# A change to a kernel

A Trainium2 kernel in raw Bass. Each change is traced through the code before it is run; then its result is given, and at the end why.

## The inputs

From the reference program:

~~~python
D_MODEL = 1024
BATCH = 1
SEQ = 512
DEPTH = 2
GRID_W = 64
CTX_LEN = 256
N_EVEN = (DEPTH + 1) // 2
N_ODD = DEPTH // 2
EPS = 1e-6
ML_HEADS = 4
ML_DK = 64
ML_DV = 128
ML_CHUNK = 64
SC_WIDTH = D_MODEL // 2
CONV_K = 3
HYB_SIZES = (ML_HEADS * ML_DK, ML_HEADS * ML_DK, ML_HEADS * ML_DV, ML_HEADS * ML_DV, 4 * ML_HEADS, SC_WIDTH, SC_WIDTH, SC_WIDTH)
HYB_IN = sum(HYB_SIZES)
HYB_OUT = ML_HEADS * ML_DV + SC_WIDTH
ATT_HEADS = 16
KV_HEADS = 4
HEAD_DIM = 64
ATT_IN = (ATT_HEADS + 2 * KV_HEADS) * HEAD_DIM
Q_BLOCK = 128
ROPE_THETA = 10000.0
MLP_HIDDEN = 4 * D_MODEL
DEPTH_2 = 1
CHUNK = 64
N_MEM = 256
SB_HEADS = 8
SB_HEAD_DIM = 64
SB_WIDTH = SB_HEADS * SB_HEAD_DIM
SB_BLOCK = 128
CONV_CH = 256
CONV_WIDTH = 31
SSM_CH = 256
SSM_GROUP = 16
SSM_GROUPS = SSM_CH // SSM_GROUP
SSM_STATE = 64
MIX_WIDTH = SB_WIDTH + CONV_CH + SSM_CH
IN_PROJ = 3 * SB_WIDTH + 2 * CONV_CH + SSM_CH
XA_HEADS = 4
XA_HEAD_DIM = D_MODEL // XA_HEADS
XA_WIDTH = XA_HEADS * XA_HEAD_DIM
def setup_inputs(seed=0):
    out = dict(first_inputs(seed))
    for name, value in second_inputs(seed + 1).items():
        if name != "x":
            out[name + "_2"] = value
    return out
def setup_inputs(seed=0):
    import zlib
    import numpy as np
    out = dict(_drawn_inputs(seed))
    spreads = {}
    factors = {'mlstm_norm_g': 6.261,
     'q_norm_g': 8.0,
     'k_norm_g': 8.0,
     'norm_mix_g_2': 6.666,
     'sb_q_norm_g_2': 8.0,
     'sb_k_norm_g_2': 8.0,
     'conv_dw_b_2': 7.826,
     'conv_ln_g_2': 8.0,
     'conv_ln_b_2': 8.0,
     'ssm_lam_re_2': 8.0,
     'ssm_lam_im_2': 3.111,
     'ssm_log_dt_2': 4.075,
     'ssm_b_re_2': 4.426,
     'ssm_b_im_2': 4.128,
     'ssm_c_re_2': 4.698,
     'ssm_c_im_2': 4.089,
     'branch_norm_g_2': 7.237,
     'norm_xa_g_2': 8.0,
     'norm_mem_g_2': 8.0,
     'xa_q_norm_g_2': 8.0,
     'xa_k_norm_g_2': 8.0,
     'norm_ffn_g_2': 8.0}
    for name, (base, spread) in spreads.items():
        noise = np.random.default_rng([zlib.crc32(name.encode()), seed]).standard_normal(out[name].shape)
        drawn = base * np.exp(spread * noise) if base else spread * noise
        out[name] = __import__('jax').numpy.asarray(drawn.astype(out[name].dtype))
    for name, factor in factors.items():
        out[name] = (out[name] * factor).astype(out[name].dtype)
    return out
~~~

## The kernel

This version passes the check below. Parts that the changes do not touch are left out, as marked.

~~~python
from contextlib import ExitStack
import numpy as np
import concourse.bass as bass
from concourse import mybir
F32 = mybir.dt.float32
F32R = mybir.dt.float32r
ALU = mybir.AluOpType
ACT = mybir.ActivationFunctionType
AX = mybir.AxisListType
P = 128
D = 1024
KC = D // P
NCTX = 256
NX = 512
NT = NCTX + NX
EPS = 1e-6
REG = {"c": (0, NCTX), "x": (NCTX, NT)}
BIG = 1e30
ML_HEADS, ML_DV = 4, 128
HID_CHUNKS = 8
MLP_QUARTERS = 4
ATT_HEADS, KV_HEADS, HEAD_DIM = 16, 4, 64
# ... lines 23 to 25 left out
RING = 4
# ... lines 27 to 30 left out
ADA_CHUNKS = 48
ADA_FIRST = 16
ADA_PE = 8
C_ONE, C_ID, C_BLK, C_MF, C_MB, C_TRI, C_NEG, C_MS = range(8)
N_CONST = 8
SWAP = [(i + 16) % 32 for i in range(32)]
# ... lines 37 to 43 left out
PC = column_numbers([("ada_b", 96), ("n1g", 16), ("n2g", 16), ("conv_w", 12), ("mn_g", 4), ("gate_b", 4),
# ... lines 45 to 69 left out
T_OUT1 = first("out1")
# ... lines 71 to 74 left out
def block_program(nc, wstream, adastream, xin, mem, cvec, pcols, consts, ropes, ssm_b, ssm_c, small, out):
    stack = ExitStack()
    with stack:
        sems = {}
        def S(name):
            if name not in sems:
                sems[name] = stack.enter_context(nc.semaphore(name))
            return sems[name]
        base = nc.sbuf_base + (-nc.sbuf_base) % 64
        at = [base]
        def sb(name, shape, dt=F32, offset=None):
            size = 4 * int(np.prod(shape[1:]))
            if offset is None:
                offset = at[0]
                at[0] += size + (-size) % 32
            assert offset + size <= nc.sbuf_usable_end, (name, offset, size)
            return nc.alloc_sbuf_tensor_at(name, shape, dt, offset=offset)
        X = sb("X", [P, KC, NT])
# ... lines 93 to 98 left out
        ada_at = at[0]
# ... lines 100 to 105 left out
        MODQ = sb("MODQ", [P, 24])
# ... lines 107 to 128 left out
        def const(i, rows=P, cols=P):
            return CST[0:rows, i, 0:cols]
        def pc(col, n=1, rows=P):
            return PCT[0:rows, col:col + n]
        def H(k):
            return (HA if k < 4 else HB)[:, k % 4]
# ... lines 135 to 142 left out
        def of_norm(n, step, value):
# ... lines 144 to 146 left out
            elif step in ("scaled", "hi", "lo"):
# ... lines 148 to 152 left out
            return sum(count(x) for x in order[:order.index(n)]) + value
# ... lines 154 to 208 left out
        CS = sb("CS", [P, 2, NX], offset=ada_at)
# ... lines 210 to 213 left out
        KH = sb("KH", [P, 2, NT], F32R, offset=arena + 63488)
        KL = sb("KL", [P, 2, NT], F32R, offset=cb_at)
        KA = sb("KA", [P, 2, NT], offset=cb_at)
        VH = sb("VH", [P, 6, KV_HEADS, P], F32R, offset=arena + 45056)
        VL = sb("VL", [P, 6, 256], F32R, offset=arena + 57344)
        VA = sb("VA", [P, 6, 256], offset=arena + 57344)
        R2 = sb("R2", [P, 2, NX], offset=ada_at + 4096)
        HT = sb("HT", [P, NX], offset=arena + 69632)
        def hsq(j, n):
            return X[:, 2 * (j % 2):2 * (j % 2) + n // NCTX, 0:NCTX]
        def hr(j, n):
# ... lines 225 to 237 stand in the diff
        RC = sb("RC", [P, NX], offset=cb_at + 6144)
        RD = sb("RD", [64, NX], offset=arena + 69632)
        SM = sb("SM", [P, ATT_HEADS * 4], F32R, offset=arena + 71680)
        IDR = sb("IDR", [P, P], F32R, offset=arena + 71936)
        def key_row(kv, kb):
            s = 3 * kv + kb // 2
            return H(s // 2)[:, s % 2, kb % 2 * P:(kb % 2 + 1) * P]
        def kv_of(n):
            return 2 * (n // 8) + n % 2
        def halves(x):
            return x.rearrange("p (a b) -> p a b", a=2)
        HJOBS = [(1 + c, r, KA[:, c, REG[r][0]:REG[r][1]], PC["kg"], r == "x") for c in range(2) for r in "xc"]
        HJOBS += [(3 + c, "x", QA[:, c, :], PC["qg"], True) for c in range(8)]
        HSPLIT = [(KH[:, c, REG[r][0]:REG[r][1]], KL[:, c, REG[r][0]:REG[r][1]]) for c in range(2) for r in "xc"]
# ... lines 252 to 257 stand in the diff
        VM = sb("VM", [P, 2, D], offset=arena + 8192)
        QS = sb("QS", [P, 4, NX], offset=arena + 16384)
        KS = sb("KS", [P, 4, NX], offset=arena + 24576)
        VS = sb("VS", [P, 4, NX], offset=arena + 32768)
        UU = sb("UU", [P, 2, NX], offset=arena + 40960)
        CY = sb("CY", [P, 2, NX], offset=arena + 45056)
# ... lines 264 to 321 left out
        SECOND = [any(b == ML_STEPS[i][1] for i in range(n)) for n, (_, b) in enumerate(ML_STEPS)]
# ... lines 323 to 339 left out
        def _(sp):
            def load(dst, src, name):
                sp.dma_start(dst, src).then_inc(S(name), 16)
            def ada(i, q=0, stride=0):
                if not isinstance(q, int) or i >= ADA_FIRST + ADA_RING:
                    sp.wait_ge(S("ada_done"), 2 * stride * q + 2 * (i - ADA_PE - ADA_RING + 1))
                load(ADA[:, i % ADA_RING, :], adastream[q * stride + i], f"ada_in{i % ADA_RING}")
            def weights(t, q=0):
                if t >= RAW_RING or not isinstance(q, int):
                    sp.wait_ge(S("w_lo"), q * 16 + t - RAW_RING + 1)
                load(RAW[:, t % RAW_RING, :], wstream[q * 16 + t], f"w_in{t % RAW_RING}")
# ... lines 351 to 353 left out
            for k in range(KC):
                load(X[:, k, :], xin[:, k, :], f"x_in{k // 2}")
# ... lines 356 to 358 left out
            for t in range(RING):
                weights(t)
            t = RING
            n_ada = ADA_FIRST
            for _ in range(32):
                weights(t)
# ... lines 365 to 367 left out
            with sp.Fori(0, MLP_QUARTERS) as q:
                for j in range(16):
                    weights(t + j, q)
                    if j < 6:
                        ada(n_ada + j, q, 12)
                    elif 8 <= j < 14:
                        ada(n_ada + j - 2, q, 12)
            t += 64
            sp.wait_ge(S("ada_done"), 2 * (2 * ADA_CHUNKS - ADA_PE))
            load(CS[:, :, :], ropes, "ropes_in")
            def stretch(t, end):
                if (end - t) // 16 > 0:
                    with sp.Fori(0, (end - t) // 16) as q:
                        for j in range(16):
                            weights(t + j, q)
# ... lines 383 to 400 stand in the diff
                sp.wait_ge(S("hn_low"), 4 + c + 1)
                if n >= 3:
                    sp.wait_ge(S("att_scores"), 6 * (n - 2))
# ... lines 404 to 409 stand in the diff
            load(SMALL[:, :], small, "small_in")
            stretch(T_OUT1 + 8, T_U2 + 8)
            sp.wait_ge(S("norm_scaled"), of_norm("2m", "scaled", KC))
            load(X[:, :, 0:NCTX], ssm_b, "b_in")
            stretch(T_U2 + 8, T_OUT2 + RING)
            sp.wait_ge(S("tile_done"), T_OUT2)
            load(CC[:, :, :, :], ssm_c, "c2_in")
            stretch(T_OUT2 + RING, LAST_TILE)
            for m in range(KC):
                sp.wait_ge(S("x_new"), of_norm("2c", "x_new", m + 1))
                sp.dma_start(out[:, m, :], X[:, m, NCTX:NT]).then_inc(S("out_done"), 16)
            sp.wait_ge(S("out_done"), 16 * KC)
        @block.gpsimd
        def _(pool):
            def low(t, q=0):
                pool.wait_ge(S("w_hi"), q * 4 + t + 1)
                for half in (slice(0, TILE // 2), slice(TILE // 2, TILE)):
                    a = pool.tensor_tensor(HL[:, t % RING, 1, half], RAW[:, t % RAW_RING, half],
                                           HL[:, t % RING, 0, half].bitcast(F32), ALU.subtract)
# ... lines 429 to 438 left out
            pool.wait_ge(S("act_once"), ACT_ONCE["cols_read"])
            pool.wait_ge(S("tile_done"), 25)
            for n in range(N_ML):
                if WITH_STATE[n]:
                    d, b = ML_STEPS[n]
                    if n >= 2:
                        pool.wait_ge(S("state_sums"), states_until(n - 1))
                    pool.tensor_tensor(KW[:, n % 2, :, :], KTOK[:, b, :, :],
                                       EK[:, b, d, :].unsqueeze(2).to_broadcast([P, ML_HEADS, 64]),
                                       ALU.mult).then_inc(S("k_weighted"), 1)
            for j, i in enumerate(CONV_ORDER):
                pool.wait_ge(S("conv_hi"), j + 1)
# ... lines 451 to 457 stand in the diff
            lows(T_OUT1 + AHEAD, T_TURNS)
            linked = [0]
            def link(ins):
                linked[0] += 1
                ins.then_inc(S("pool_link"), 1)
                pool.wait_ge(S("pool_link"), linked[0])
            def tt(out, a, b, op):
                return pool.tensor_tensor(out, a, b, op)
            def turn_products(wide):
                wc = prm(R_W7C).unsqueeze(2).to_broadcast([P, KC, wide])
                ws = prm(R_W7S).unsqueeze(2).to_broadcast([P, KC, wide])
# ... lines 469 to 473 left out
            def turn_sums(wide):
                c1, s1 = TC[:, :, wide:2 * wide], TS_[:, :, wide:2 * wide]
                tt(c1, c1, PX[:, 0, :, 0:wide], ALU.subtract)
# ... lines 477 to 480 left out
                tt(prm(R_W7C), prm(R_T0), prm(R_T1), ALU.subtract)
                link(tt(prm(R_W7S), prm(R_T2), prm(R_T2), ALU.add))
            pool.wait_ge(S("dve_once"), ONCE["prm_ready"])
            pool.wait_ge(S("att_low"), ATT_HEADS // 2)
# ... lines 485 to 497 left out
        def _(pe):
# ... lines 499 to 505 left out
            def banks_free(t, q, wide=False):
# ... lines 507 to 511 left out
                for e in "AV":
# ... lines 513 to 515 left out
                    elif need and seen.get(e, 0) < need:
                        pe.wait_ge(S("free_" + e), need)
                        seen[e] = need
            def gemm(t, regions, src, q=0, nk=KC, ready=None):
                pe.wait_ge(S("w_lo"), q * per["T"] + t + 1)
                banks_free(t, q)
                w = HL[:, t % RING]
# ... lines 523 to 532 left out
            def gemm_pair(t, regions, src, q=0, nk=KC, ready=None, order=None):
# ... lines 534 to 536 left out
                for k in order:
                    ready(k)
                    a = src(k)
                    for tt in (t, t + 1):
                        if k == order[0] and tt > t:
                            banks_free(tt, q)
                        for wp, ap in ((0, 0), (0, 1), (1, 0)):
                            for bk, lo, hi in parts(tt % 2, regions):
                                mm = pe.matmul(PS[:, bk, 0:hi - lo], HL[:, tt % RING, wp, k * P:(k + 1) * P], a[:, ap, lo:hi],
# ... lines 546 to 562 left out
            def wide_product(t, k, kk, width, b, bk):
                for wp, ap in ((0, 0), (0, 1), (1, 0)):
                    mm = pe.matmul(PS[:, bk, 0:width], H(k)[:, ap, b * P:(b + 1) * P],
                                   HL[:, t % RING, wp, kk * width:(kk + 1) * width],
# ... lines 567 to 590 left out
            def keep_clock(n, bk=4):
                for _ in range(n):
                    pe.matmul(PS[:, bk, 0:NCTX], const(C_ONE), CST[:, 0:2, :].rearrange("p n m -> p (n m)"), start=True, stop=True)
# ... lines 594 to 624 left out
            def mlp(layer, t0, regions):
                nid = f"{layer}b"
                def quarter(q, t):
                    gemm_pair(t, regions, H, ready=lambda k: pe.wait_ge(S("norm_lo"), of_norm(nid, "lo", k + 1)))
# ... lines 629 to 647 left out
            def row_turns():
# ... lines 649 to 653 left out
                pe.wait_ge(S("act_once"), ACT_ONCE["rho_rows"])
# ... lines 655 to 661 left out
            def mlstm():
                def decay_and_scores(n):
# ... lines 664 to 666 left out
                    dst = PS[:, 0, :]
# ... lines 668 to 677 left out
                    if n >= 2:
                        if n > 2:
                            pe.wait_ge(S("q_weighted"), n - 2)
                        if n == 3:
                            pe.wait_ge(S("act_once"), ACT_ONCE["sel_set"])
# ... lines 683 to 690 left out
                def sums(n):
# ... lines 692 to 697 left out
                    for c in range(2):
                        dst = PS[:, 4 + c, 0:2 * (ML_DV + 1)]
                        if n >= 2:
                            pe.matmul(dst, QW[:, n % 2, c, :], STATE[d][:, c, :], start=True, stop=True)
                        for i in range(2):
                            o = slice(i * (ML_DV + 1), (i + 1) * (ML_DV + 1))
                            mm = pe.matmul(dst[:, o], DT[:, n % 2, 2 * c + i, :], V1[:, b, 2 * c + i, :], start=(n < 2),
# ... lines 705 to 716 left out
                def turn(i):
                    b = ML_STEPS[DONE[i]][1]
                    pe.wait_ge(S("h_norm"), i + 1)
                    if TURN_BANK[i] in TURN_BANK[:i]:
                        pe.wait_ge(S("h_out"), i - TURN_BANK[:i][::-1].index(TURN_BANK[i]))
                    for h in range(ML_HEADS):
                        mm = pe.transpose(PS[:, TURN_BANK[i], h * P:(h + 1) * P], HS[:, b, h, :], const(C_ID))
                    mm.then_inc(S("h_turn"), 1)
                pe.wait_ge(S("act_once"), ACT_ONCE["mask_set"])
                pe.wait_ge(S("gate_rows"), 6)
                pe.wait_ge(S("act_once"), ACT_ONCE["k_tok"])
                pe.wait_ge(S("act_once"), ACT_ONCE["cols_read"])
                pe.wait_ge(S("free_V"), freed_by["V"][25])
                pe.wait_ge(S("free_A"), freed_by["A"][25])
                for s in range(N_ML + 1):
# ... lines 732 to 735 left out
                    if s - 3 in DONE:
                        turn(DONE.index(s - 3))
# ... lines 738 to 740 left out
            for v in range(2):
                for k in range(KC):
                    mm = pe.matmul(PS[:, 2 * v + k // 4, k % 4 * P:(k % 4 + 1) * P],
                                   CV[:, k, v:v + 1].to_broadcast([P, P]), const(C_ID), start=True, stop=True)
# ... lines 745 to 754 left out
            gemm_pair(t, "cx", H, ready=ready)
            for i in range(2, 5):
                gemm(t + i, "cx", H)
# ... lines 758 to 760 left out
            for i in range(16):
                gemm(t, "cx", H)
# ... lines 763 to 769 left out
            def mix0_ready(k):
# ... lines 771 to 776 left out
                else:
                    pe.wait_ge(S("conv_lo"), CONV_ORDER.index(k - 4) + 1)
            gemm_pair(t, "cx", H, ready=mix0_ready, order=[4 + i for i in CONV_ORDER[:2]] + [0, 1, 2, 3] + [4 + i for i in CONV_ORDER[2:]])
            for j in range(2, 8):
                gemm(t + j, "cx", H)
# ... lines 782 to 788 left out
            def head_sum(j):
                lo, hi = REG[HJOBS[j][1]]
# ... lines 791 to 793 left out
                if j >= 2:
                    pe.wait_ge(S("hn_scaled"), j - 1)
                pe.matmul(spans(PS[:, 5 + 2 * (j % 2), 0:hi - lo]), const(C_BLK), hsq(j, hi - lo),
                          start=True, stop=True).then_inc(S("hn_sum"), 1)
            for i in range(1, SLOTS + 1):
                if i < SLOTS:
                    gemm(t, ["c", "x"] if i < 3 else "x", H)
                    t += 1
# ... lines 802 to 808 stand in the diff
            def rows_read(v):
                if v >= 0 and v % 5 == 4:
                    pe.wait_ge(S("att_shift"), v // 5 + 1)
                elif v >= 0:
                    pe.wait_ge(S("att_max"), 4 * (v // 5) + v % 5 + 1)
            def att_rows(n, b):
# ... lines 815 to 822 left out
            def att_turn(n):
                pe.wait_ge(S("att_max"), 4 * n + 4)
                for b in range(4):
                    mm = pe.matmul(PS[0:1, 2 * (n % 2), b * P:(b + 1) * P], SM[:, 4 * n + b:4 * n + b + 1],
                                   IDR[:, :], start=True, stop=True)
                mm.then_inc(S("att_turn"), 1)
            def att_scores(n, kb):
                g, kv = 6 * n + kb, kv_of(n)
                if g >= 2:
                    pe.wait_ge(S("att_exp"), g - 1)
                dst = PS[:, 4 + g % 2, :]
                pe.matmul(dst, KHL[:, kv, kb * P:(kb + 1) * P], QB[:, n % 3, :], start=True, stop=False)
                if kb == 0:
                    pe.wait_ge(S("att_shift"), n + 1)
                pe.matmul(dst, key_row(kv, kb), QC[:, n % 3, :], start=False, stop=True).then_inc(S("att_scores"), 1)
            def att_values(g):
                n, kb = g // 6, g % 6
                kv = kv_of(n)
                high, rest, _ = PROBS[g % 3]
                if kb == 0 and n >= 2:
                    pe.wait_ge(S("att_out"), n - 1)
                dst = halves(PS[:, 6 + n % 2, :])
                pe.wait_ge(S("att_ph"), g + 1)
                pe.matmul(dst, VH[:, kb, kv, :], high, start=(kb == 0), stop=False)
                pe.matmul(halves(PS[0:64, 6 + n % 2, :]), VL[:, kb, 64 * kv:64 * kv + 64], high,
                          start=False, stop=(kb == 5), skip_group_check=True)
                pe.wait_ge(S("att_prob"), g + 1)
                pe.matmul(dst, VH[:, kb, kv, :], rest, start=False, stop=(kb == 5)).then_inc(S("att_values"), 1)
# ... lines 851 to 855 left out
            for g in range(6 * ATT_HEADS):
                n, kb = g // 6, g % 6
                att_scores(n, kb)
                if g >= 3:
                    att_values(g - 3)
                if kb < 2 and n + 1 < ATT_HEADS:
                    att_rows(n + 1, kb + 2)
                if kb == 2 and n + 1 < ATT_HEADS:
                    att_turn(n + 1)
                if kb >= 4 and n + 2 < ATT_HEADS:
                    att_rows(n + 2, kb - 4)
            for g in range(6 * ATT_HEADS - 3, 6 * ATT_HEADS):
                att_values(g)
            gemm_pair(t, "x", H, ready=lambda k: pe.wait_ge(S("att_low"), k + 1))
            for j in range(2, 8):
                gemm(t + j, "x", H)
# ... lines 872 to 874 left out
            def head_sums(hd, j):
# ... lines 876 to 880 left out
                for i in range(len(parts)):
                    mm = pe.matmul(PS[:, 5 + 2 * (j % 2), 0:n], const(m), hd.sq[:, (hd.first_square[j] + i) % 2, 0:n],
# ... lines 883 to 887 left out
            gemm_pair(t, "x", H, ready=ready)
            for i in range(2, 6):
                gemm(t + i, "x", H)
            t += 6
            def conv_sum(i):
                pe.wait_ge(S("cv_in"), i + 1)
                for c in range(2):
                    mm = pe.matmul(PS[:, 6, :], const(C_ONE), (CY if i == 0 else CH)[:, c, 0:NX],
# ... lines 896 to 906 left out
            for i in range(SLOTS2 + 1):
# ... lines 908 to 910 left out
                elif i < 17:
                    gemm(t, "c" if i > 8 else "x", H)
                    t += 1
                elif i < 19:
                    gemm_banks(t, 4, range(2), (0, 1) if i == 17 else (2, 3))
                    t += 4
                for j, job in enumerate(HEADS2.jobs):
                    if job[0] == i - 1:
# ... lines 919 to 946 left out
            for g in range(4):
# ... lines 948 to 950 left out
                for i in range(4):
                    c, part = 4 * (g % 2) + i, g // 2
# ... lines 953 to 1016 left out
            def mix_ready(m):
# ... lines 1018 to 1021 left out
                pe.wait_ge(S("mix_lo"), MIX_ORDER.index(m) + 1)
# ... lines 1023 to 1070 left out
            gemm_pair(t, "x", H, ready=lambda k: pe.wait_ge(S("xa_low"), k + 1))
# ... lines 1072 to 1076 left out
            def group(t, n, before):
                gemm_pair(t, "x", H, ready=lambda k: pe.wait_ge(S("norm_lo"), of_norm("2c", "lo", k + 1)))
# ... lines 1079 to 1088 left out
        def _(act):
            def high(t, q=0):
# ... lines 1091 to 1093 left out
                if t >= RING or not isinstance(q, int):
                    act.wait_ge(S("tile_done"), q * per["T"] + t - RING + 1)
                act.activation(HL[:, t % RING, 0, :], RAW[:, t % RAW_RING, :], ACT.Copy).then_inc(S("w_hi"), 1)
# ... lines 1097 to 1099 left out
            def evac(t, regions, dst, func=ACT.Copy, scale=1.0, sem="free_A"):
# ... lines 1101 to 1104 left out
            def square(n, k, lo, hi, sem, value):
# ... lines 1106 to 1108 left out
                act.activation(SQ[:, k % 2, lo:hi], X[:, k, lo:hi], ACT.Square).then_inc(S("norm_sq"), 1)
# ... lines 1110 to 1171 left out
            act.activation(CB[:, :, :], PS[:, 0:4, :].rearrange("p (v b) n -> p v (b n)", v=2),
                           ACT.Copy).then_inc(S("c_rows_read"), 1)
# ... lines 1174 to 1187 left out
            for i in range(4):
# ... lines 1189 to 1198 left out
                if i == 2:
                    act.wait_ge(S("gate_rows"), 2)
                    act.activation(A8[0:36, :], RA[:, :], ACT.Copy).then_inc(S("row_hi"), 1)
                if i == 3:
                    act.wait_ge(S("dve_once"), ONCE["v_ones"])
                    for j, (b, bk) in enumerate(((2, 2), (3, 3), (0, 0), (1, 1), (4, 5), (5, 6))):
# ... lines 1205 to 1208 left out
                        a = act.activation(V1[:, b, :, 0:ML_DV], by_head(PS[:, bk, :]), ACT.Copy)
                    a.then_inc(S("free_V"), 4)
            for i in range(4):
# ... lines 1212 to 1217 left out
                if i == 0:
                    act.wait_ge(S("gate_rows"), 3)
                    act.activation(RHOW[:, :], RHOW[:, :], ACT.Exp).then_inc(S("act_once"), 1)
                    act.wait_ge(S("pe_once"), PE_ONCE["k_turn"])
                    for j in range(3):
                        a = act.activation(KTOK[:, 2 * j:2 * j + 2, :, :].rearrange("p b h n -> p (b h n)"), PS[:, 4 + j, :], ACT.Copy)
                    a.then_inc(S("act_once"), 1)
                if i == 1:
# ... lines 1226 to 1229 left out
                    act.activation(RHO[:, :, :, :], PS[:, 7, 96:120].rearrange("p (d c b) -> p d c b", d=2, c=2),
                                   ACT.Copy).then_inc(S("act_once"), 1)
                    act.wait_ge(S("gate_rows"), 4)
                    act.activation(M8[0:36, :], RM[:, :], ACT.Copy).then_inc(S("row_hi"), 1)
                    act.activation(RA[:, :], RA[:, :], ACT.Exp).then_inc(S("act_once"), 1)
                if i == 2:
                    act.wait_ge(S("gate_rows"), 5)
                    act.wait_ge(S("act_once"), ACT_ONCE["row_exp"])
                    act.activation(E8[0:36, :], RA[:, :], ACT.Copy).then_inc(S("row_hi"), 1)
                if i == 3:
                    act.wait_ge(S("gate_rows"), 6)
                    act.activation(NIDR[:, :], const(C_ID), ACT.Copy, scale=-1.0)
                    act.activation(SEL[0][:, :, :], T8[0:100, 0, :].unsqueeze(2).to_broadcast([100, ML_HEADS, 64]), ACT.Copy)
                    for d in range(2):
                        a = act.activation(MASKR[:, d, :], const(C_MF if d == 0 else C_MB), ACT.Copy)
                    a.then_inc(S("act_once"), 1)
# ... lines 1246 to 1254 left out
            def first_half(n):
                d, b = ML_STEPS[n]
                act.wait_ge(S("inverse"), n + 1)
                for h in range(ML_HEADS):
                    a = act.activation(HS[:, b, h, :], numerators()[:, h // 2, h % 2, 0:ML_DV], ACT.Copy,
# ... lines 1260 to 1275 left out
            def high_h(i):
                b = ML_STEPS[DONE[i]][1]
                act.wait_ge(S("h_out"), i + 1)
                act.activation(HA[:, :, 0, tok(b)], HS[:, b, :, :], ACT.Copy).then_inc(S("h_hi"), 1)
            def high_conv(i):
                act.activation(HB[:, i, 0, :], CO[:, i, :], ACT.Copy).then_inc(S("conv_hi"), 1)
            act.wait_ge(S("tile_done"), 25)
            for s in range(N_ML + 3):
                if s < N_ML:
                    decays(s)
                if s == 0:
                    act.activation(SEL[1][:, :, :], T8[0:100, 1, :].unsqueeze(2).to_broadcast([100, ML_HEADS, 64]),
                                   ACT.Copy).then_inc(S("act_once"), 1)
# ... lines 1289 to 1295 left out
                if s - 1 in DONE:
                    squares(DONE.index(s - 1))
                if s - 3 in DONE:
                    high_h(DONE.index(s - 3))
# ... lines 1300 to 1316 left out
            def head_rsqrt(j):
                lo, hi = REG[HJOBS[j][1]]
                act.wait_ge(S("hn_sum"), j + 1)
                if j >= 2:
                    act.wait_ge(S("hn_scaled"), j - 1)
# ... lines 1322 to 1324 left out
                act.activation(r, r, ACT.Exp, scale=-0.5).then_inc(S("hn_rsqrt"), 1)
                act.wait_ge(S("hn_rsqrt"), 3 * j + 2)
                act.activation(spans(R2[:, j % 2, 0:hi - lo]), r, ACT.Square).then_inc(S("hn_rsqrt"), 1)
            def values_high():
                act.wait_ge(S("free_V"), freed_by["V"][T_OUT1 - 10])
                act.activation(VH[:, :, :, 64:P], const(C_ONE)[:, 0:64].unsqueeze(1).unsqueeze(1).to_broadcast([P, 6, KV_HEADS, 64]),
# ... lines 1331 to 1344 stand in the diff
                        if slot != i:
                            continue
                        src = bank(t % 2, r)
                        if j >= 2:
                            act.wait_ge(S("hn_sum"), j - 1)
                        act.activation(dst, src, ACT.Copy, scale=pc(g))
                        a = act.activation(hsq(j, dst.shape[-1]), spans(src), ACT.Square)
                        a.then_inc(S("hn_square"), 1)
                    act.wait_ge(S("hn_square"), sum(x[0] <= i for x in HJOBS))
                    act.sem_inc(S("free_A"), 1)
                    t += 1
                for j, job in enumerate(HJOBS):
                    if job[0] == i - 1:
# ... lines 1358 to 1369 stand in the diff
                if g >= 3:
                    act.wait_ge(S("att_values"), g - 2)
                act.activation(full, halves(PS[:, 4 + g % 2, :]), ACT.Exp, scale=HEAD_DIM ** -0.5).then_inc(S("att_exp"), 1)
                act.wait_ge(S("att_exp"), g + 1)
                act.activation(high, full, ACT.Copy).then_inc(S("att_ph"), 1)
            def att_high(c):
                act.wait_ge(S("att_out"), 2 * c + 2)
                act.activation(H(c)[:, 0, NCTX:NT], RC[:, :], ACT.Copy).then_inc(S("att_high"), 1)
# ... lines 1378 to 1385 stand in the diff
            for i in range(8):
                tile(t)
                square("1b", i, NCTX, NT, "x_new", of_norm("1a", "x_new", i + 1))
                t += 1
            norm_root("1b", "cx")
            norm("1b", "x", shift((1, 3)))
            mlp(1, t, "x", "2a")
            t += 64
            def head_evac(hd, t, s, reg="x"):
                j = max(i for i in range(len(hd.jobs)) if hd.first_square[i] <= s)
                _, parts, n, _, _ = hd.jobs[j]
                dst, g = parts[s - hd.first_square[j]]
# ... lines 1398 to 1401 left out
                act.activation(dst, bank(t % 2, reg), ACT.Copy, scale=pc(g))
# ... lines 1403 to 1416 left out
            for i in range(2):
                tile(t)
                act.activation(UU[:, i, :], bank(t % 2, "x"), ACT.Copy).then_inc(S("free_A"), 1)
# ... lines 1420 to 1427 left out
            for i in range(SLOTS2 + 1):
# ... lines 1429 to 1432 left out
                elif i < SLOTS2:
# ... lines 1434 to 1436 left out
                for j, job in enumerate(HEADS2.jobs):
                    if job[0] == i - 1:
# ... lines 1439 to 1458 left out
            for g in range(4):
                act.wait_ge(S("bt_done"), g + 1)
                act.activation(BT[:, g // 2, 4 * (g % 2):4 * (g % 2) + 4, :],
                               PS[:, 4 + g % 2, :].rearrange("p (c n) -> p c n", n=P), ACT.Copy).then_inc(S("bt_ready"), 1)
# ... lines 1463 to 1499 left out
            def mix_high(k):
                act.wait_ge(S("mix_scaled"), k + 1)
                act.activation(H(MIX_ORDER[k])[:, 0, NCTX:NT], TB[:, k % 4, :], ACT.Copy).then_inc(S("mix_hi"), 1)
# ... lines 1503 to 1538 left out
            def xa_turned(n):
# ... lines 1540 to 1543 left out
                act.activation(XT[:, h % 2, :, b * P:(b + 1) * P], PS[:, 2 + n % 2, 0:NCTX].rearrange("p (k q) -> p k q", k=2),
                               ACT.Copy).then_inc(S("xa_turned"), 1)
            def xa_high(h):
                act.wait_ge(S("xa_values"), h + 1)
                for dc in range(2):
                    act.activation(H(2 * h + dc)[:, 0, NCTX:NT], PS[:, 4 + 2 * (h % 2) + dc, :],
                                   ACT.Copy).then_inc(S("xa_high"), 1)
# ... lines 1551 to 1571 left out
            def group(t, q, n, before):
                for j in range(n):
# ... lines 1574 to 1581 left out
                    act.activation(HID[:, j, 0, x], VB[:, j % 2, x], ACT.Copy).then_inc(S("hid_hi"), 1)
# ... lines 1583 to 1589 left out
        def _(dve):
            linked = [0]
            def link(ins):
                linked[0] += 1
                ins.then_inc(S("dve_link"), 1)
                dve.wait_ge(S("dve_link"), linked[0])
# ... lines 1596 to 1615 left out
            def norm_root(n, regions):
# ... lines 1617 to 1622 left out
                dve.scalar_tensor_tensor(r, t, 3.0 * D, r, ALU.subtract, ALU.mult).then_inc(S("norm_root"), 1)
# ... lines 1624 to 1677 left out
            def mlp(layer, t0, regions, next_norm):
                lo, hi = span(regions)
                free0 = freed_by["V"][t0]
                def quarter(q):
                    def low(j):
                        dve.wait_ge(S("hid_v"), q * 8 + 32 * layer + j + 1)
                        dve.wait_ge(S("hid_hi"), q * 8 + 32 * layer + j + 1)
                        dve.tensor_tensor(HID[:, j, 1, lo:hi], T2[:, j % 2, lo:hi],
                                          HID[:, j, 0, lo:hi].bitcast(F32), ALU.subtract).then_inc(S("hid_ready"), 1)
# ... lines 1687 to 1699 left out
                    for m in range(8):
# ... lines 1701 to 1709 left out
                        if layer == 0 and m == 7:
                            dve.wait_ge(S("ada_done"), q * 24 + 2 * (60 - ADA_PE))
                            columns = MOD[:, 1, :, :].rearrange("p n c -> p (n c)")
                            dst = columns[:, 24 * q:24 * q + 24] if isinstance(q, int) else columns[:, bass.ds(q * 24, 24)]
                            dve.tensor_copy(dst, MODQ[:, :]).then_inc(S("mod_copied"), 1)
# ... lines 1715 to 1720 left out
            def ada(i, q=0, stride=0):
# ... lines 1722 to 1728 left out
                for v in range(2):
                    col = 2 * i + v
                    dst = columns[:, col:col + 1] if i < ADA_CHUNKS else MODQ[:, col - 2 * ADA_CHUNKS:col - 2 * ADA_CHUNKS + 1]
# ... lines 1732 to 1734 left out
                    dve.tensor_tensor_reduce(ADJ[:, :], tile, CB[:, v, :], 1.0, 0.0, ALU.mult, ALU.add,
                                             dst).then_inc(S("ada_done"), 1)
# ... lines 1737 to 1750 left out
            def bank_ready(base, i, n, tiles):
                if i < n - 1:
                    dve.wait_ge(S("bank_done"), base + i + 1)
# ... lines 1754 to 1771 left out
            part = [6.28125, 0.00193500518798828125]
# ... lines 1773 to 1853 left out
            dve.tensor_tensor(RA[:, :], RA[:, :], RB[:, :], ALU.subtract).then_inc(S("gate_rows"), 1)
# ... lines 1855 to 1870 left out
            dve.tensor_tensor(blocks(RA[:, :]), blocks(RA[:, :]), MU[:, 1, :].unsqueeze(2).to_broadcast([36, 6, P]),
                              ALU.subtract).then_inc(S("gate_rows"), 1)
            for i in range(4):
# ... lines 1874 to 1897 left out
                if i == 1:
                    dve.wait_ge(S("act_once"), ACT_ONCE["cols_read"])
                    dve.tensor_tensor(blocks(RA[:, :]), MU[:, 0, :].unsqueeze(2).to_broadcast([36, 6, P]), blocks(RM[:, :]),
                                      ALU.subtract).then_inc(S("gate_rows"), 1)
                    dve.wait_ge(S("row_hi"), 2)
                    dve.tensor_tensor(M8[64:100, :], RM[:, :], M8[0:36, :].bitcast(F32),
                                      ALU.subtract).then_inc(S("gate_rows"), 1)
                if i == 2:
                    dve.wait_ge(S("row_hi"), 3)
                    dve.tensor_tensor(E8[64:100, :], RA[:, :], E8[0:36, :].bitcast(F32),
                                      ALU.subtract).then_inc(S("gate_rows"), 1)
# ... lines 1909 to 1917 left out
            def weights(n):
                d, b = ML_STEPS[n]
                if n >= 2:
                    dve.wait_ge(S("summed"), n - 1)
                    dve.wait_ge(S("scores"), n + 1)
                    dve.tensor_tensor(QW[:, n % 2, :, :], QT[:, :, tok(b)],
                                      PS[:, 2:4, 2 * P:3 * P], ALU.mult).then_inc(S("q_weighted"), 1)
                dve.wait_ge(S("scores"), n + 1)
                dve.wait_ge(S("decay"), n + 1)
                w = DT[:, n % 2, :, :].rearrange("p (h b) n -> p b h n", b=2)
                s = PS[:, 2:4, 0:2 * P].rearrange("p b (h n) -> p b h n", n=P)
                dve.tensor_tensor(w, w, s, ALU.mult).then_inc(S("masked"), 1)
# ... lines 1930 to 1956 left out
            def normed(i):
# ... lines 1958 to 1960 left out
                dve.tensor_tensor(HS[:, b, :, :], HS[:, b, :, :], RT[:, i % 2, :].unsqueeze(2).to_broadcast([P, ML_HEADS, ML_DV]),
# ... lines 1962 to 1966 left out
            def low_h(i):
                b = ML_STEPS[DONE[i]][1]
                dve.wait_ge(S("h_hi"), i + 1)
                dve.tensor_tensor(HA[:, :, 1, tok(b)], HS[:, b, :, :], HA[:, :, 0, tok(b)].bitcast(F32),
                                  ALU.subtract).then_inc(S("mix0_lo"), 1)
# ... lines 1972 to 1976 left out
            for s in range(N_ML + 3):
                if s < N_ML:
                    weights(s)
# ... lines 1980 to 1986 left out
                if s - 2 in DONE:
                    normed(DONE.index(s - 2))
                if s - 3 in DONE:
                    gated(DONE.index(s - 3))
                    low_h(DONE.index(s - 3))
# ... lines 1992 to 2008 left out
            for i, bk in enumerate((0, 1, 2, 3, 4, 7)):
# ... lines 2010 to 2013 left out
            def head_scale(j):
                _, r, dst, _, _ = HJOBS[j]
                n = dst.shape[-1]
                dve.wait_ge(S("hn_rsqrt"), 3 * j + 3)
                r, t2 = hr(j, n), spans(R2[:, j % 2, 0:n])
                link(dve.scalar_tensor_tensor(t2, spans(PS[:, 5 + 2 * (j % 2), 0:n]), HEAD_DIM * EPS, t2, ALU.add, ALU.mult))
                link(dve.scalar_tensor_tensor(r, t2, 3.0 * HEAD_DIM, r, ALU.subtract, ALU.mult))
                refined(spans(dst), spans(dst), r, HEAD_DIM).then_inc(S("hn_scaled"), 1)
            def head_rope(j):
                _, r, dst, _, rope = HJOBS[j]
                if not rope:
                    return
                dve.wait_ge(S("hn_scaled"), j + 1)
                link(dve.stream_shuffle(HT[:, :], dst, SWAP))
                dve.tensor_tensor(HT[:, :], HT[:, :], CS[:, 1, :], ALU.mult)
# ... lines 2029 to 2034 stand in the diff
                dve.tensor_tensor(lo, HJOBS[j][2], hi.bitcast(F32), ALU.subtract).then_inc(S("hn_low"), 1)
            va, vl = (v[:, :, :].rearrange("p b (k d) -> p b k d", d=64) for v in (VA, VL))
# ... lines 2037 to 2050 stand in the diff
                dve.wait_ge(S("att_rows"), u + 1)
                at_ = 2 * ((5 * n + b) % 2)
                src = PS[:, at_:at_ + 2, :].rearrange("p b n -> p (b n)")[:, 0:NT]
                dve.reduce_max(SM[:, u:u + 1], src, AX.X).then_inc(S("att_max"), 1)
            def att_shift(n):
                dve.wait_ge(S("att_turn"), n + 1)
                if n >= 3:
                    dve.wait_ge(S("att_scores"), 6 * (n - 2))
                dve.tensor_scalar(QC[64:65, n % 3, :], PS[0:1, 2 * (n % 2), :], -1.0, None,
                                  ALU.mult).then_inc(S("att_shift"), 1)
            def att_out(n):
                p = slice(64 * (n % 2), 64 * (n % 2) + 64)
                dve.wait_ge(S("att_values"), 6 * n + 6)
                if n:
                    dve.wait_ge(S("att_out"), n)
                link(dve.reciprocal(RD[:, :], PS[64:P, 6 + n % 2, :]))
                dve.tensor_tensor(RC[p, :], PS[0:64, 6 + n % 2, :], RD[:, :], ALU.mult).then_inc(S("att_out"), 1)
            def att_low(c):
                dve.wait_ge(S("att_high"), c + 1)
                dve.tensor_tensor(H(c)[:, 1, NCTX:NT], RC[:, :], H(c)[:, 0, NCTX:NT].bitcast(F32),
                                  ALU.subtract).then_inc(S("att_low"), 1)
                dve.wait_ge(S("att_low"), c + 1)
            for b in range(4):
                att_max(0, b)
            att_shift(0)
            for b in range(2):
                att_max(1, b)
            for n in range(ATT_HEADS):
                if n + 1 < ATT_HEADS:
# ... lines 2080 to 2092 stand in the diff
                acc_square("2m", k, 0, NCTX)
            residual_tiles(t + 10, "x", (1, 2), "1a", "1b")
            gains(1, 4, PC["n2g"] + KC)
            norm_root("1b", "cx")
            norm("1b", "x", shift((1, 3)))
            plain_gains(1, PC["memg"])
# ... lines 2099 to 2101 left out
            def heads_scale(hd, j):
# ... lines 2103 to 2105 left out
                for dst, _ in parts:
                    a = refined(dst, dst, hd.hr[:, j % 2, 0:n], dim)
# ... lines 2108 to 2127 left out
            def discretize(g):
                if g == 0:
                    dve.wait_ge(S("b_in"), 16)
                b = [X[:, 4 * g:4 * g + 4, i * P:(i + 1) * P] for i in range(2)]
                fr, fi = (prm(i)[:, 4 * g:4 * g + 4].unsqueeze(2).to_broadcast([P, 4, P]) for i in (R_FR, R_FI))
# ... lines 2133 to 2138 left out
                dve.tensor_tensor(b[0], b[0], BX[:, 0], ALU.subtract)
# ... lines 2140 to 2152 left out
            for i in range(SLOTS2 + 1):
# ... lines 2154 to 2164 left out
                for j, job in enumerate(HEADS2.jobs):
                    if job[0] == i - 1:
# ... lines 2167 to 2204 left out
            def table(x, c):
                return x[:, c, :].unsqueeze(1).to_broadcast([P, 8, P])
            dve.wait_ge(S("turns_ready"), 1)
            link(dve.tensor_scalar(prm(R_W7N), prm(R_W7S), -1.0, None, ALU.mult))
            def turn_in(c):
# ... lines 2210 to 2215 left out
                link(dve.tensor_tensor(into[:, 1], into[:, 1], DTM[:, 0, :], ALU.subtract))
            def state(c):
# ... lines 2218 to 2240 left out
                dve.scalar_tensor_tensor(XX[:, 1, :], XX[:, 1, :], -1.0, DTM[:, 0, :], ALU.mult,
                                         ALU.subtract).then_inc(S("states"), 1)
# ... lines 2243 to 2277 left out
            def mix_low(k):
                m = MIX_ORDER[k]
                dve.wait_ge(S("mix_hi"), k + 1)
                dve.tensor_tensor(H(m)[:, 1, NCTX:NT], TB[:, k % 4, :], H(m)[:, 0, NCTX:NT].bitcast(F32),
                                  ALU.subtract).then_inc(S("mix_lo"), 1)
# ... lines 2283 to 2329 left out
            def xa_low(h):
                for dc in range(2):
                    k = 2 * h + dc
                    dve.wait_ge(S("xa_high"), k + 1)
                    dve.tensor_tensor(H(k)[:, 1, NCTX:NT], PS[:, 4 + 2 * (h % 2) + dc, :],
                                      H(k)[:, 0, NCTX:NT].bitcast(F32), ALU.subtract).then_inc(S("xa_low"), 1)
# ... lines 2336 to 2349 left out
            def group(t, q, n, before):
                def low(j):
                    dve.wait_ge(S("hid_hi"), q * 8 + 64 + before + j + 1)
                    dve.tensor_tensor(HID[:, j, 1, x], VB[:, j % 2, x], HID[:, j, 0, x].bitcast(F32),
                                      ALU.subtract).then_inc(S("hid_ready"), 1)
# ... lines 2355 to 2521 left out
~~~

## The check

Each version is built for the chip and then run in the instruction-level simulator with its race detector on. The run must end, and the outputs must be finite and agree with the reference within bounds. A version can fail by a data race, a semaphore race, a deadlock, NaN or inf, wrong values, a read of memory that it has not written, or a refusal by the build. The simulator fills memory that was never written with NaN and refuses most reads of bytes that still belong to an earlier tile.

## Change 1, to the kernel above

~~~diff
--- before.py
+++ after.py
@@ -225,13 +225,13 @@
             return X[:, 4 + 2 * (j % 2):4 + 2 * (j % 2) + n // NCTX, 0:NCTX]
         def spans(x):
             return x.rearrange("p (a n) -> p a n", n=NCTX)
-        PH01 = sb("PH01", [P, 2, 2, 256], F32R, offset=ada_at)
-        PL01 = sb("PL01", [P, 2, 2, 256], F32R, offset=ada_at + 4096)
-        PA01 = sb("PA01", [P, 2, 2, 256], offset=ada_at + 4096)
+        XR = sb("XR", [P, KC, NT], F32R, offset=base)
+        HTL = sb("HTL", [P, NX], offset=ada_at + 6144)
         PH2 = sb("PH2", [P, 2, NT], F32R, offset=hb_at + 12288)
         PL2 = sb("PL2", [P, 2, NT], F32R, offset=hb_at + 18432)
         PA2 = sb("PA2", [P, 2, NT], offset=hb_at + 18432)
-        PROBS = [(PH01[:, i], PL01[:, i], PA01[:, i]) for i in range(2)]
+        PROBS = [(XR[:, 2 * i:2 * i + 2, 0:256], XR[:, 4 + 2 * i:6 + 2 * i, 0:256], X[:, 4 + 2 * i:6 + 2 * i, 0:256])
+                 for i in range(2)]
         PROBS += [(PH2[:, :, 0:256], PL2[:, :, 0:256], PA2[:, :, 0:256])]
         QB = sb("QB", [P, 3, NX], F32R, offset=arena + 63488)
         QC = sb("QC", [P, 3, NX], F32R, offset=cb_at)
@@ -252,6 +252,9 @@
         HSPLIT += [(QH[:, c, :], QL[:, c, :]) for c in range(8)]
         ROPED = [sum(x[4] for x in HJOBS[:j]) for j in range(len(HJOBS) + 1)]
         SLOTS = 11
+        LATE_ROPE = [1, 3, 5, 7]
+        LATE_HIGH = 8
+        LATE_LOW = [1, 3, 5, 7, 9]
         SMALL = sb("SMALL", [P, 1536], offset=ada_at)
         PRM = sb("PRM", [P, 24, KC], offset=prm_at)
         KM = sb("KM", [P, KC, NCTX], offset=arena)
@@ -383,18 +386,21 @@
                     t += (end - t) // 16 * 16
                 for j in range(t, end):
                     weights(j)
-            stretch(t, T_OUT1 + RING)
+            stretch(t, T_OUT1 + 1)
             def move(dst, src, name):
                 sp.dma_start(dst.bitcast(F32), src.bitcast(F32)).then_inc(S(name), 16)
-            sp.wait_ge(S("hn_low"), 4)
             for kv in range(KV_HEADS):
+                if kv % 2 == 0:
+                    sp.wait_ge(S("hn_low"), kv + 2)
                 p, c = slice(64 * (kv % 2), 64 * (kv % 2) + 64), kv // 2
                 move(KHL[0:64, kv, :], KH[p, c, :], "k_in")
                 move(KHL[64:P, kv, :], KL[p, c, :], "k_in")
                 for i in range(3):
                     s = 3 * kv + i
                     move(H(s // 2)[0:64, s % 2, 0:256], KH[p, c, 256 * i:256 * i + 256], "k_in")
-            weights(T_OUT1 + RING)
+                if kv == 1:
+                    stretch(T_OUT1 + 1, T_OUT1 + 3)
+            stretch(T_OUT1 + 3, T_OUT1 + RING + 1)
             sp.wait_ge(S("k_in"), 16 * 5 * KV_HEADS)
             for n in range(ATT_HEADS):
                 p, c = slice(64 * (n % 2), 64 * (n % 2) + 64), n // 2
@@ -404,6 +410,7 @@
                 move(QB[0:64, n % 3, :], QH[p, c, :], f"q_in{n % 3}")
                 move(QB[64:P, n % 3, :], QH[p, c, :], f"q_in{n % 3}")
                 move(QC[0:64, n % 3, :], QL[p, c, :], f"q_in{n % 3}")
+            sp.wait_ge(S("att_values"), 6 * ATT_HEADS)
             load(X[:, :, 0:NCTX], mem, "mem_in")
             stretch(T_OUT1 + RING + 1, T_OUT1 + 8)
             sp.wait_ge(S("att_low"), ATT_HEADS // 2)
@@ -451,7 +458,15 @@
                 pool.tensor_tensor(HB[:, i, 1, :], CO[:, i, :], HB[:, i, 0, :].bitcast(F32),
                                    ALU.subtract).then_inc(S("conv_lo"), 1)
             lows(25 + AHEAD, T_OUT1 + AHEAD)
+            def head_low(j):
+                hi, lo = HSPLIT[j]
+                pool.wait_ge(S("hn_low"), j)
+                pool.wait_ge(S("hn_high"), j + 1)
+                pool.tensor_tensor(lo, HJOBS[j][2], hi.bitcast(F32), ALU.subtract).then_inc(S("hn_low"), 1)
+            head_low(6)
             for g in range(6 * ATT_HEADS):
+                if g % 6 == 0 and g // 6 in LATE_LOW:
+                    head_low(7 + LATE_LOW.index(g // 6))
                 pool.wait_ge(S("att_ph"), g + 1)
                 high, rest, full = PROBS[g % 3]
                 pool.tensor_tensor(rest, full, high.bitcast(F32), ALU.subtract).then_inc(S("att_prob"), 1)
@@ -802,7 +817,8 @@
                 for j, job in enumerate(HJOBS):
                     if job[0] == i - 1:
                         head_sum(j)
-            pe.wait_ge(S("hn_low"), len(HJOBS))
+            keep_clock(20)
+            pe.wait_ge(S("hn_scaled"), len(HJOBS))
             pe.wait_ge(S("dve_once"), ONCE["v_split"])
             pe.wait_ge(S("k_in"), 16 * 5 * KV_HEADS)
             pe.wait_ge(S("act_once"), ACT_ONCE["att_fixed"])
@@ -1331,14 +1347,17 @@
                                ACT.Copy)
                 act.activation(VH[:, :, :, 0:64], VA[:, :, :].rearrange("p b (k d) -> p b k d", d=64),
                                ACT.Copy).then_inc(S("act_once"), 1)
-            def fixed():
+            def fixed_keys(k):
+                act.activation(H(k)[64:P, :, 0:256], const(C_ID)[64:P, 64:65].unsqueeze(1).to_broadcast([64, 2, 256]), ACT.Copy)
+            def fixed_queries():
+                act.activation(IDR[:, :], const(C_ID), ACT.Copy)
                 act.wait_ge(S("k_in"), 16 * 5 * KV_HEADS)
-                act.activation(IDR[:, :], const(C_ID), ACT.Copy)
-                act.activation(QC[64:P, :, :], const(C_ID)[64:P, 0:1].unsqueeze(1).to_broadcast([64, 3, NX]), ACT.Copy)
-                for k in range(6):
-                    a = act.activation(H(k)[64:P, :, 0:256], const(C_ID)[64:P, 64:65].unsqueeze(1).to_broadcast([64, 2, 256]), ACT.Copy)
-                a.then_inc(S("act_once"), 1)
-            for i in range(1, SLOTS + 3):
+                act.activation(QC[64:P, :, :], const(C_ID)[64:P, 0:1].unsqueeze(1).to_broadcast([64, 3, NX]),
+                               ACT.Copy).then_inc(S("act_once"), 1)
+            def head_high(j):
+                act.wait_ge(S("hn_ready"), j + 1)
+                act.activation(HSPLIT[j][0], HJOBS[j][2], ACT.Copy).then_inc(S("hn_high"), 1)
+            for i in range(1, SLOTS + 1):
                 if i < SLOTS:
                     tile(t)
                     for j, (slot, r, dst, g, _) in enumerate(HJOBS):
@@ -1358,12 +1377,13 @@
                         head_rsqrt(j)
                 if i == 1:
                     values_high()
+                if 4 <= i < 10:
+                    fixed_keys(i - 4)
+                for j, job in enumerate(HJOBS[:-1]):
+                    if job[0] == i - 3:
+                        head_high(j)
                 if i == SLOTS:
-                    fixed()
-                for j, job in enumerate(HJOBS):
-                    if job[0] == i - 3:
-                        act.wait_ge(S("hn_ready"), j + 1)
-                        act.activation(HSPLIT[j][0], job[2], ACT.Copy).then_inc(S("hn_high"), 1)
+                    fixed_queries()
             def att_exp(g):
                 high, _, full = PROBS[g % 3]
                 act.wait_ge(S("att_scores"), g + 1)
@@ -1378,8 +1398,10 @@
             for g in range(6 * ATT_HEADS):
                 att_exp(g)
                 n = g // 6
-                if g % 6 == 0 and n >= 3 and n % 2:
-                    att_high((n - 3) // 2)
+                if g % 6 == 3 and n == LATE_HIGH:
+                    head_high(len(HJOBS) - 1)
+                if g % 6 == 4 and n >= 2 and n % 2 == 0:
+                    att_high((n - 2) // 2)
             att_high(ATT_HEADS // 2 - 1)
             for k in range(KC):
                 square("2m", k, 0, NCTX, "mem_in", 16)
@@ -2029,6 +2051,16 @@
                 link(dve.tensor_tensor(dst, dst, CS[:, 0, :], ALU.mult))
                 dve.tensor_tensor(dst, dst, HT[:, :], ALU.add).then_inc(S("hn_roped"), 1)
                 dve.wait_ge(S("hn_roped"), ROPED[j] + 1)
+            def rope_part(j, part):
+                dst = HJOBS[j][2]
+                if part == 0:
+                    link(dve.stream_shuffle(HTL[:, :], dst, SWAP))
+                elif part == 1:
+                    link(dve.tensor_tensor(HTL[:, :], HTL[:, :], CS[:, 1, :], ALU.mult))
+                elif part == 2:
+                    link(dve.tensor_tensor(dst, dst, CS[:, 0, :], ALU.mult))
+                else:
+                    dve.tensor_tensor(dst, dst, HTL[:, :], ALU.add).then_inc(S("hn_ready"), 1)
             def head_low(j):
                 dve.wait_ge(S("hn_high"), j + 1)
                 hi, lo = HSPLIT[j]
@@ -2037,14 +2069,13 @@
             dve.wait_ge(S("act_once"), ACT_ONCE["v_high"])
             dve.tensor_tensor(vl, va, VH[:, :, :, 0:64].bitcast(F32), ALU.subtract).then_inc(S("dve_once"), 1)
             n_jobs = len(HJOBS)
-            for i in range(n_jobs + 4):
-                if i < n_jobs:
-                    head_scale(i)
-                if 1 <= i <= n_jobs:
+            for i in range(n_jobs):
+                head_scale(i)
+                if i:
                     head_rope(i - 1)
                     dve.sem_inc(S("hn_ready"), 1)
-                if i >= 4:
-                    head_low(i - 4)
+                if 3 <= i < 9:
+                    head_low(i - 3)
             dve.wait_ge(S("act_once"), ACT_ONCE["att_fixed"])
             def att_max(n, b):
                 u = 4 * n + b
@@ -2080,13 +2111,16 @@
                     att_max(n + 1, 2)
                     att_max(n + 1, 3)
                     att_shift(n + 1)
-                if n >= 3 and n % 2:
-                    att_low((n - 3) // 2)
                 if n:
                     att_out(n - 1)
                 if n + 2 < ATT_HEADS:
                     att_max(n + 2, 0)
                     att_max(n + 2, 1)
+                if n >= 2 and n % 2 == 0:
+                    att_low((n - 2) // 2)
+                if n in LATE_ROPE:
+                    dve.wait_ge(S("att_out"), n)
+                    rope_part(len(HJOBS) - 1, LATE_ROPE.index(n))
             att_out(ATT_HEADS - 1)
             att_low(ATT_HEADS // 2 - 1)
             for k in range(KC):
~~~

### Trace

1. The diff, hunk by hunk.
 - Probability slots 0 and 1 move from `ada_at` to views of X, columns 0:256 (`XR`, `X`). `HTL` is added at `ada_at + 6144`.
 - New constants: `LATE_ROPE`, `LATE_HIGH = 8`, `LATE_LOW = [1, 3, 5, 7, 9]`.
 - SP: key moves start at `hn_low` 2 and 4, with weight loads in between. The `mem` load waits for `att_values` 96.
 - Pool: `head_low(6)`, then jobs 7 to 11 inside the attention loop.
 - PE: `keep_clock(20)` on bank 4, and `hn_scaled` 12 replaces `hn_low` 12.
 - ACT: `fixed` is split into `fixed_keys` and `fixed_queries`. The slot loop goes from `range(1, SLOTS + 3)` to `range(1, SLOTS + 1)`, `head_high` skips the last job, and one late `head_high` is added. `att_high` moves.
 - DVE: `rope_part` is added, the loop is cut to 12 trips with lows 0 to 5, `att_low` moves and late rope parts are added.

2. Job table. `HJOBS` gives (slot 1: j=0,1), (slot 2: j=2,3), then `(3 + c, ...)` for c=0..7, so j=4..11 sit in slots 3..10. There are 12 jobs and `SLOTS` is 11.

3. X as probability storage. `hsq` uses chunks 0..3 and `hr` chunks 4..7, columns 0:256. Could the first exp, writing X[:,4:6], hit a live `hr`? PE waits `hn_scaled` 12 before the attention scores, and the exp waits `att_scores`. `refined` is what increments `hn_scaled`, so every use of `hr` is finished. `hsq` was read by `head_sum`, which precedes `hn_rsqrt` and so `hn_scaled`. The `mem` load into the same columns waits `att_values >= 96`, the last reader. Closed.

4. `HTL`. `R2` covers `ada_at + 4096` to `+ 8192`, so `HTL` is its second half, slot 1. Job 11 uses that slot in `head_scale(11)`, on DVE. The first part runs at n=1, after `hn_scaled` 12 has released PE and attention has progressed. Parts 0 to 2 are linked, so each completes before the next reads. Part 3 increments `hn_ready`. Closed.

5. Count `hn_ready`. DVE trips i=1..11 each give one `sem_inc`, for jobs 0..10, making 11. `rope_part(11, 3)` at n=7 gives 12, and `head_high(11)` waits for 12. This agrees.

6. Count `hn_low`. DVE trips i=3..8 run `head_low(0..5)`, giving 6. Pool waits `hn_low >= j` before each of its own, so j=6 follows DVE's six. SP needs 2 for kv=0 (jobs 0,1) and 4 for kv=2. Query head n needs `4 + n//2 + 1`. Semaphore values have one order. Closed, if the waits on `hn_high` are met.

7. Fixed keys. `fixed_keys(0)` writes H columns 0:256 at i=4 after `tile(t)`. PE uses region "c" only for `i < 3`, so later gemms read 256:768. SP's first key move needs `hn_low` 2, given at DVE trip 4 after `head_scale(4)`, which depends on slot 3. The "c" reads are over by then. The moves use partitions 0:64 and the fills 64:128. `QC[64:P]` overlies `KL`, and its fill waits for all 20 moves. Closed.

8. Count `hn_high` on ACT. The loop is now `for i in range(1, SLOTS + 1)`, so i=1..11, and `head_high(j)` runs when `job[0] == i - 3`.
 - i=4: slot 1, j=0,1.
 - i=5: slot 2, j=2,3.
 - i=6: slot 3, j=4.
 - i=8: slot 5, j=6.
 - i=11: slot 8, j=9.
 Slot 9, job 10, needs i=12, which the old bound reached (i up to 13). `HJOBS[:-1]` drops only job 11. Is job 10 handled elsewhere? The attention loop has just one call, `head_high(len(HJOBS) - 1)`, which is job 11. The hunks and the printed lines around `att_exp` and `att_high` join without a gap, so nothing is hidden there. The semaphore holds 10 at the end of the slot loop, and its only later increment is at `g % 6 == 3 and n == 8`, g=51.

9. Who waits for the eleventh increment? Pool: `LATE_LOW.index(7)` is 3, so at g=42 it runs `head_low(10)` with `pool.wait_ge(S("hn_high"), 11)`. Earlier trips: j=6 needs 7, j=7 at g=6 needs 8, j=8 at g=18 needs 9, j=9 at g=30 needs 10. All are met by the ten increments. At g=42 the value is 10.

10. Can ACT reach g=51 meanwhile? Pool has given `att_prob` for g=0..41, value 42. PE's `att_values(42)` waits `att_prob >= 43`, so `att_values` stays at 42. ACT's `att_exp(45)` waits `att_values >= g - 2`, that is 43. ACT therefore stops at g=45, before g=51. Pool waits for ACT, ACT for PE, PE for Pool. The cycle involves no timing and holds on every schedule.

11. SP as a possible way out: it neither increments `hn_high` nor `att_prob`. DVE increments neither as well. The cycle is not broken. Even without it, `QH` of job 10 would never be written by its `head_high`, though heads 12 and 13 read it.

12. Remaining places. The moved `att_high(c)` at n=2c+2, kb=4 waits `att_out` 2c+2, which is `att_out(n-1)`, placed before `att_low` in DVE's trip n. RC is next written in trip n+1, after `att_low`. Closed. `keep_clock(20)` writes bank 4, also the first score bank, and PE's matmuls complete in order. The bank assignment of the last tiles is left out, so an overlap with an evacuation cannot be judged.

13. Weighing. The certain fault is the missing `head_high(10)`: `hn_high` stops at 10, Pool waits for 11 at g=42, and ACT cannot pass g=45. The bank 4 question is unproved. The forecast is a deadlock in the middle of attention.

Verdict before the run: it deadlocks (chance of passing: 3 in 100).

### Result

The version deadlocked.

~~~text
DeadlockException: Deadlock detected!
simulate(): machine quiescent with 36 timeline(s) still parked — deadlock:
  core 0 I-1322: parked on SemWait { wait: SyncWait { sync_type: semaphore, id: 139, ant_name: Some("hn_high"), wait_mode: sem_ge_imm, wait_value: Some(11), wait_reg: None }, receive_overhead_ns: 35 }
  core 0 I-15784: parked on SemWait { wait: SyncWait { sync_type: semaphore, id: 123, ant_name: Some("att_values"), wait_mode: sem_ge_imm, wait_value: Some(43), wait_reg: None }, receive_overhead_ns: 8 }
[cut]
~~~

## Trying a fix

Steps 8 to 10 found this fault: Pool's wait for `hn_high` 11 and ACT's for `att_values` 43 match the parked lines; the rest is cut. A repair must issue `head_high(10)` before Pool's g=42; one more slot trip does so, after `fixed_queries`.

~~~diff
--- before.py
+++ after.py
@@ -1358,5 +1358,5 @@
                 act.wait_ge(S("hn_ready"), j + 1)
                 act.activation(HSPLIT[j][0], HJOBS[j][2], ACT.Copy).then_inc(S("hn_high"), 1)
-            for i in range(1, SLOTS + 1):
+            for i in range(1, SLOTS + 2):
                 if i < SLOTS:
                     tile(t)
~~~

Trip i=12 runs only `head_high(10)`, so `hn_high` reaches 11 before attention. Its `hn_ready` 11 needs `head_scale(11)`, whose `hn_rsqrt` comes from ACT's trip 11. The twelfth increment follows at g=51, before Pool needs it at g=54. The remaining risk is a race or wrong value in the second half of attention or at the `mem` load, which the deadlock hid; the printed waits there appear sufficient. Chance of passing: 88 in 100.

The patched version passed the check.

The run confirms that the deadlock is gone and that no fault behind it shows; the patched version was not run on a chip. The patch cures the fault: trip i=12 really issues the write of job 10's high half and its increment. It gives up nothing of the change, since job 11 stays late. The try's bound "before Pool's g=42" is stricter than needed: Pool only waits there, and any place on ACT after its slot trip 11 and before its `att_exp(45)` would end the cycle. `keep_clock(20)` and the moved buffers passed only together with the rest, so no hunk is proven alone.

## Why change 1 failed

The deciding rule comes from the code: every wait needs increments that add up to its value and that can run before it. Before the change `range(1, SLOTS + 3)` went up to i=13, so the offset of 3 in `job[0] == i - 3` still served slots 9 and 10, jobs 10 and 11. Only job 11 was given a later place. Engines run separate streams joined by semaphores, so a chip would hang as well (not run).

The trace in hindsight. Step 8 decided the case by finding that job 10 needs the trip i=12, which the new bound no longer reaches; steps 9 and 10 hold and gave both waits before the run. Step 12 left open whether `keep_clock(20)` meets a live bank 4, since the bank lines are left out. The patched version keeps that call, so its pass settles the doubt for the simulator only. The pass likewise found nothing against the X, `HTL` and `RC` reuse closed in steps 3, 4 and 12.

To carry over. When a pipelined loop's bound is shortened, list which job each remaining trip serves at its offset. Then compare the sum of the increments that can run before each consumer's wait with the value it waits for.
